# A change to a kernel

A Trainium2 kernel in raw Bass. Each change is traced through the code before it is run; then its result is given, and at the end why.

## The inputs

From the reference program:

~~~python
D_MODEL = 1024
BATCH = 1
SEQ = 256
DEPTH = 2
CHUNK = 64
Q_BLOCK = 128
A_HEADS = 8
A_HEAD_DIM = 64
A_WIDTH = A_HEADS * A_HEAD_DIM
IDX_HEADS = 8
IDX_DIM = 64
TOPK_MAX = 256
B_HEADS = 8
B_Q_LORA = 384
B_KV_LORA = 256
B_NOPE = 64
B_ROPE = 32
B_QK = B_NOPE + B_ROPE
B_V = 64
B_WIDTH = B_HEADS * B_V
ROPE_BASE = 10000.0
REL_BUCKETS = 32
REL_MAX_DIST = 128
D_FF = 2816
CONV_W = 3
EPS = 1e-6
IN_SIZES = (A_WIDTH, A_WIDTH, A_WIDTH,
            IDX_HEADS * IDX_DIM, IDX_DIM, IDX_HEADS,
            B_Q_LORA, B_KV_LORA, B_ROPE,
            D_MODEL, D_MODEL)
IN_COLS = 3 * A_WIDTH + IDX_HEADS * IDX_DIM + IDX_DIM + IDX_HEADS + B_Q_LORA + B_KV_LORA + B_ROPE + 2 * D_MODEL
DEPTH_2 = 1
CTX_LEN = 256
GRID_W = 64
H_A = 4
DK_A = 128
DV_A = 128
C_A = H_A * DV_A
SHORT_CONV = 5
H_B = 8
N_B = 64
C_B = H_B * N_B
LORA_W = 64
LORA_A = 64
LORA_G = 128
A_COLS = 4 * C_A + 4 * H_A
B_COLS = 3 * C_B + 2 * LORA_W + 2 * LORA_A + LORA_G
N_GROUPS = 4
EXPERTS_PER_GROUP = 8
def setup_inputs(seed=0):
    out = dict(first_inputs(seed))
    for name, value in second_inputs(seed + 1).items():
        if name != "x":
            out[name + "_2"] = value
    return out
def setup_inputs(seed=0):
    import zlib
    import numpy as np
    out = dict(_drawn_inputs(seed))
    spreads = {}
    factors = {'rel_bias': 2.832,
     'a_q_norm': 8.0,
     'a_k_norm': 6.389,
     'b_cq_norm': 8.0,
     'b_ckv_norm': 7.262,
     'b_q_norm': 8.0,
     'b_k_norm': 8.0,
     'b_gate': 8.0,
     'conv_b': 3.935,
     'c_ctx_2': 23.728,
     'ada_b_2': 6.837,
     'norm_mix_g_2': 5.797,
     'norm_ffn_g_2': 23.212,
     'gdn_a_log_2': 4.444,
     'gdn_onorm_g_2': 49.494,
     'rwkv_w2_2': 36.0,
     'rwkv_a0_2': 8.0,
     'rwkv_a2_2': 3.142,
     'rwkv_k_k_2': 53.176,
     'rwkv_k_a_2': 6.174,
     'rwkv_lnx_g_2': 64.0,
     'rwkv_lnx_b_2': 200.0,
     'router_grp_b_2': 200.0,
     'router_exp_b_2': 64.0,
     'ctx_2': 8.0,
     'rwkv_w0_2': 8.0}
    for name, (base, spread) in spreads.items():
        noise = np.random.default_rng([zlib.crc32(name.encode()), seed]).standard_normal(out[name].shape)
        drawn = base * np.exp(spread * noise) if base else spread * noise
        out[name] = __import__('jax').numpy.asarray(drawn.astype(out[name].dtype))
    for name, factor in factors.items():
        out[name] = (out[name] * factor).astype(out[name].dtype)
    return out
~~~

## The kernel

This version passes the check below. Parts that the changes do not touch are left out, as marked.

~~~python
import math
from contextlib import ExitStack
from itertools import chain, zip_longest
import concourse.bass as bass
import numpy as np
from concourse import mybir
ALU = mybir.AluOpType
ACT_F = mybir.ActivationFunctionType
AX = mybir.AxisListType.X
F32 = mybir.dt.float32
U8 = mybir.dt.uint8
P = 128
# ... lines 13 to 21 left out
ROPE = 32
# ... lines 23 to 35 left out
RH = 8
N_EXP = 32
CH = 64
# ... lines 39 to 56 left out
def offsets(parts):
    out, at = {}, 0
# ... lines 59 to 61 left out
    out["all"] = at
    return out
COL = offsets([(f"{n}{l}", w) for l in range(DEPTH) for n, w in (
    ("mix", KD), ("ffn", KD), ("aq", 1), ("ak", 1), ("cq", 3), ("ckv", 2), ("bq", 1), ("bk", 1),
    ("conv", 4 * 2 * FT))] + [("ada_b", 48), ("c", KD), ("cc", KD), ("mix2", KD), ("ffn2", KD), ("gconv", 60)])
ROW = offsets([("mu", B_COLS), ("w0", 1024), ("a0", 1024), ("k_k", 512), ("k_a", 512), ("r_k", 512),
               ("lnx_g", 512), ("lnx_b", 512), ("a_log", 8), ("dt", 8), ("onorm", 128), ("rb", 36), ("fin", D)])
K1 = offsets([("ident", P), ("cos", TT * 16), ("sin", TT * 16), ("hidden", TT * S), ("bucket", 2 * S - 1), ("flip", P)])
# ... lines 70 to 76 stand in the diff
def kept_row(n):
    return 4 * (n % 8) + 64 * (n // 8 % 2)
def constants():
    k1 = np.zeros((P, K1["all"]), np.float32)
    k1[:, K1["ident"]:K1["ident"] + P] = np.eye(P)
    k1[:, K1["flip"]:K1["flip"] + P] = np.eye(P)[::-1]
    half = ROPE // 2
    inv = np.float32(10000.0) ** (-np.arange(half, dtype=np.float32) / np.float32(half))
    ang = np.arange(S, dtype=np.float32)[:, None] * inv[None, :]
    for m in range(TT):
        k1[:, K1["cos"] + m * 16:K1["cos"] + m * 16 + 16] = np.cos(ang[m * P:(m + 1) * P])
        k1[:, K1["sin"] + m * 16:K1["sin"] + m * 16 + 16] = np.sin(ang[m * P:(m + 1) * P])
        tq = m * P + np.arange(P)
        ok = (np.arange(S)[None, :] // 64) <= (tq // 64)[:, None]
        k1[:, K1["hidden"] + m * S:K1["hidden"] + (m + 1) * S] = np.where(ok, 0.0, HIDDEN)
    rel = np.arange(-(S - 1), S)
# ... lines 93 to 96 left out
    k1[bucket, K1["bucket"] + np.arange(2 * S - 1)] = 1.0
    k2a = np.zeros((P, K2A["all"]), np.float32)
    k2 = np.zeros((P, K2["all"]), np.float32)
    s, t = np.arange(P)[:, None], np.arange(P)[None, :]
    i, j = np.arange(P)[:, None] % CH, np.arange(CH)[None, :]
    def put_a(name, a):
        k2a[:, K2A[name]:K2A[name] + a.shape[1]] = a
    def put(name, a):
        k2[:, K2[name]:K2[name] + a.shape[1]] = a
    put_a("shift", 0.5 * (np.abs(s - t) == 1) - 1.0 * (s == t))
    put_a("shift_n", 0.5 * ((s == 0) & (t == P - 1)))
    put_a("shift_p", 0.5 * ((s == P - 1) & (t == 0)))
    put("reset16", np.broadcast_to(1.0 * (np.arange(T2 * P) % 16 != 0), (P, T2 * P)))
    put("reset4", np.broadcast_to(1.0 * (np.arange(T2 * P // 16) % 4 != 0), (P, T2 * P // 16)))
    for d in range(2):
        before = (s < t) if d == 0 else (s > t)
# ... lines 113 to 116 left out
        put_a(f"cum{d}", 1.0 * incl - 1.0 * (early & same))
        put_a(f"cumx{d}", 1.0 * (before & same) - 1.0 * (early & same))
# ... lines 119 to 123 left out
        put_a(f"col3{d}", c3)
        near = (i < j) if d == 0 else (i > j)
        far = (i > j) if d == 0 else (i < j)
        put_a(f"strictT{d}", 1.0 * near)
        put_a(f"nstrictT{d}", -1.0 * near)
        put_a(f"inclT{d}", 1.0 * (near | (i == j)))
# ... lines 130 to 136 stand in the diff
    k3[:, K3["earlier"]:K3["earlier"] + P] = 1.0 * (s < t)
    k3[:, K3["iota"]:K3["iota"] + 512] = np.arange(512.0)
    k3[:, K3["slot"]:K3["slot"] + 1] = s
    k3[:, K3["skip"]:K3["skip"] + 8] = -1e6 * (s != kept_row(np.arange(8)))
    k3[:, K3["spare"]:K3["spare"] + 20] = np.where(s == kept_row(np.arange(20)), 2.0 * S + np.arange(20) % 16, 1e6)
    k3[:, K3["index"]:K3["index"] + 8] = np.arange(8.0)
    k3[:, K3["ones"]:K3["ones"] + P] = 1.0
    return k1, np.concatenate([k2a, k2, k3], 1)
# ... lines 145 to 152 left out
    def __init__(self, base, at=0):
        self.base, self.at = base, at
# ... lines 155 to 167 left out
def build(nc, stream, experts_in, experts_out, cols, rows, k1, k2, lora, x_in, ctx_in, rel_bias, out):
    sizes = slab_sizes()
    starts = np.concatenate([[0], np.cumsum(sizes)]).tolist()
    with ExitStack() as ctx:
# ... lines 172 to 178 left out
        cc = sb("columns", [P, COL["all"]])
# ... lines 180 to 211 left out
        def program(PE=None, DVE=None, ACT=None, POOL=None, SP=None):
# ... lines 213 to 262 left out
            def load_expert(g, mark=None):
# ... lines 264 to 266 left out
                full = expert_full[slot_of[g]] if w < N_EXP else extra_full[3 * ((w - N_EXP) // 2) + g % 3]
                slot = expert_slots[slot_of[g]]
                if w < N_EXP:
                    if SP:
                        if mark:
                            SP.wait_ge(done[mark[0]], mark[1])
                        if g % 3 < 2:
                            e = w + g % 3
                            SP.dma_start(slot, experts_in[P * e:P * e + P, :]).then_inc(full, 16)
                        else:
                            SP.dma_start(slot.rearrange("p (a b) -> p a b", a=2),
                                         experts_out[P * w:P * w + 2 * P, :].rearrange("(a p) b -> p a b", a=2))\
                                .then_inc(full, 16)
                elif POOL:
                    POOL.wait_ge(done[mark[0]], mark[1])
                    at = w - N_EXP
                    if g % 3 < 2:
                        row_ = bass.IndirectOffsetOnAxis(ap=rows_i[:, at + g % 3:at + g % 3 + 1], axis=0)
                        POOL.indirect_dma_start(out=slot, out_offset=None, in_=experts_in, in_offset=row_,
                                                bounds_check=N_EXP * P - 1, oob_is_err=False).then_inc(full, 16)
                    else:
                        for j in range(2):
                            row_ = bass.IndirectOffsetOnAxis(ap=rows_i[:, at + j:at + j + 1], axis=0)
                            POOL.indirect_dma_start(out=slot[:, 2 * D * j:2 * D * j + 2 * D], out_offset=None,
                                                    in_=experts_out, in_offset=row_,
                                                    bounds_check=N_EXP * P - 1, oob_is_err=False).then_inc(full, 16)
# ... lines 293 to 344 left out
            copy_act = lambda dst, src: nc.scalar.activation(dst, src, ACT_F.Copy)
            in_columns = lambda a: a.rearrange("p h n -> p (h n)")
            turn_blocks = lambda dst, src: nc.vector.transpose(in_columns(dst), in_columns(src))
            def pe_after(fn, *marks):
                if PE:
                    for who, n in marks:
                        PE.wait_ge(done[who], n)
                    fn().then_inc(pe_done, 1)
                c.pe += 1
                return "pe", c.pe
            def dve_after(fn, *marks):
                if DVE:
                    for who, n in marks:
                        DVE.wait_ge(done[who], n)
                    fn().then_inc(dve_done, 1)
                c.dve += 1
                return "dve", c.dve
            def act_after(fn, *marks):
                if ACT:
                    for who, n in marks:
                        ACT.wait_ge(done[who], n)
                    fn().then_inc(act_done, 1)
                c.act += 1
                return "act", c.act
            def pool_after(fn, *marks):
                if POOL:
                    for who, n in marks:
                        POOL.wait_ge(done[who], n)
                    fn().then_inc(pool_done, 1)
                c.pool += 1
                return "pool", c.pool
# ... lines 376 to 421 left out
            kc2 = get(3240)
# ... lines 423 to 437 left out
            def k2a(name, n=P, at=0):
                return kc2[:, K2A[name] + at:K2A[name] + at + n]
# ... lines 440 to 466 left out
            def modulation_products(j, b):
                g, part = divmod(j, 4)
# ... lines 469 to 505 left out
            def context_rows(mark):
                if SP:
                    SP.wait_ge(done[mark[0]], mark[1])
                    SP.dma_start(ctx_sb, ctx_in.rearrange("b (m p) d -> p (b m) d", p=P)).then_inc(ctx_full, 16)
                    SP.dma_start(kc2[:, 0:K2A["all"]], k2[:, 0:K2A["all"]]).then_inc(block2_full, 16)
# ... lines 511 to 1134 left out
            def project(T, s, w):
# ... lines 1136 to 1146 left out
                if b % 2:
                    part_mark[T, s] = out_act(b, lambda: copy_act(o, v), p)
                else:
                    part_mark[T, s] = out_dve(b, lambda: nc.vector.tensor_copy(o, v), p)
            def shift(s, seqs=(0, 1)):
                at = PARTS[s][0]
                for seq in seqs:
                    n = used_columns(s, seq)
                    both = []
                    for i in range(2):
# ... lines 1157 to 1159 left out
                        def products():
                            mm(bank[b][:, 0:n], k2a("shift"), bc[:, 2 * seq + i, at:at + n], start=True, stop=False)
                            return mm(bank[b][:, 0:n], k2a("shift_n" if i == 0 else "shift_p"),
# ... lines 1163 to 1205 left out
            chainmem = [get(4, RH, CH) for _ in range(2)]
# ... lines 1207 to 1211 left out
            rbs, rks, avs = [[get(RH, CH) for _ in range(2)] for _ in range(3)]
# ... lines 1213 to 1224 left out
            y = after_mu(TT, RH, CH)
            products_room = [pool_room, after_mu(512)]
            dcols = [[small(4, 3) for _ in range(2)] for _ in range(2)]
            bonus, bonus_add, rsk, stat = small(TT, RH), small(2, RH), small(T2, RH), small(4, RH)
# ... lines 1229 to 1244 left out
            for T in range(T2):
# ... lines 1246 to 1254 left out
                def low_out():
                    last = copy_act(flat(loT[:, T, :, :]), bank[b][:, 0:2 * P])
                    return copy_act(gT[:, T - 2, :], bank[b][:, 2 * P:3 * P]) if T >= 2 else last
# ... lines 1258 to 1271 left out
                    project(T, 2, w2)
                    if T == 3:
                        close_slab()
                    yield
                yield from shift(2)
            all4 = lambda a: a.unsqueeze(1).to_broadcast([P, 4, P])
# ... lines 1278 to 1283 stand in the diff
            def chain_unit(n, d):
                seq, step = divmod(n, 2)
                par, late = n % 2, seq == 1
                T = 2 * seq + (step if d == 0 else 1 - step)
                pr = pair[d]
                by_head = pr.rearrange("p g (i w n) -> p (g i) w n", i=4, w=2)
                by_chunk = pr.rearrange("p c (i w n) -> p c i w n", i=4, w=2)
                full = [pr[:, b, :].rearrange("p (h n) -> p h n", n=CH) for b in range(2)]
                X, Xt, Mt, Y, N0, Wt, U = Xs[d], Xts[d], Mts[d], Ys[d], N0s[d], Wts[d], Us[d]
                rb, rk, av, st, ak = rbs[d], rks[d], avs[d], states[d], Ys[d]
# ... lines 1294 to 1296 left out
                head_of = lambda q: 2 * (q % 4) + q // 4
                mask = lambda name: by8(k2a(f"{name}{d}", CH))
                ready, before = prepared[n, d], step_end.get((n - 1, d), (shifted[0], shifted[2]))
                first = 0 if d == 0 else 1
                def by_position(w, A, B):
                    for i in range(4):
                        for g, c_ in QUADS:
# ... lines 1304 to 1314 stand in the diff
                p = pe_after(key_products, *ready, *before)
                def key_masks():
                    last = tt(ak, by_head[:, :, 0, :], mask("strictT"), ALU.mult)
                    return tt(rk, by_head[:, :, 1, :], mask("inclT"), ALU.mult) if late else last
                m_keys = dve_after(key_masks, p)
                yield
                def turned_products():
                    last = by_position(0, bT, aT)
                    return by_position(1, bT, rT) if late else last
                p = pe_after(turned_products, m_keys)
                def turned_masks():
                    link(tt(Mt, by_head[:, :, 0, :], mask("nstrictT"), ALU.mult))
                    link(tt(Mt, Mt, by8(eye), ALU.add))
                    link(tt(Xt, Mt, mask("lv0T"), ALU.mult))
                    last = turn_blocks(X, Xt)
                    return tt(rb, by_head[:, :, 1, :], mask("inclT"), ALU.mult) if late else last
# ... lines 1331 to 1356 stand in the diff
                    for i in range(4):
                        for c_, g in QUADS:
                            q = 4 * g + i
                            last = mm(by_chunk[half[g], c_, i, 0, :], aa[half[c_], head_of(q), :], Xt[half[c_], q, :],
                                      start=True, stop=True)
                    return last
                p_wt = pe_after(keys_turned, m_xt)
                m_wt = act_after(lambda: copy_act(Wt, by_chunk[:, :, :, 0, :]), p_wt)
                yield
                moved = pr[:, 1, :].rearrange("p (w i n) -> p w i n", w=2, i=4)[:, 0, :, :]
                def state_values(c_):
                    for i in range(4):
                        for g in range(2):
                            h = 2 * i + g
                            last = mm(moved[half[g], i, :], kd[half[c_], h, :], v[half[c_], h, :], start=(i == 0), stop=False)
                    return last
                def values():
                    for q in range(RH):
                        for c_ in range(2):
                            mm(full[0][half[c_], q, :], Xt[half[c_], q, :], av[half[c_], head_of(q), :],
# ... lines 1377 to 1380 left out
                for c_ in (first, 1 - first):
                    hc = half[c_]
                    def correct(g):
                        for i in range(4):
                            last = mm(full[0][hc, 4 * g + i, :], Wt[half[g], c_, i, :], N0[half[g], c_, i, :],
# ... lines 1386 to 1390 left out
                    m_u = dve_after(lambda: nc.vector.tensor_copy(U[hc, :, :], full[0][hc, :, :]), p)
                    yield
                    def move():
                        if c_ != first:
                            state_values(c_)
                        for i in range(4):
                            for g in range(2):
                                last = mm(moved[half[g], i, :], bb[hc, 2 * i + g, :], U[hc, 4 * g + i, :],
# ... lines 1399 to 1409 left out
                if late:
                    def outputs():
                        for i in range(4):
                            for g in range(2):
                                q = 4 * g + i
                                for c_ in range(2):
                                    mm(by_head[half[c_], q, 0, :], rb[half[c_], q, :], U[half[c_], q, :],
                                       start=(i == 0), stop=False)
                                for c_ in range(2):
                                    last = mm(by_head[half[c_], q, 0, :], rk[half[c_], q, :], v[half[c_], head_of(q), :],
# ... lines 1420 to 1423 left out
                    def state_outputs():
                        for i in range(4):
                            for g, c_ in QUADS:
                                last = mm(by_head[half[c_], 4 * g + i, 0, :], rT[half[g], i, half[c_]],
                                          N0[half[g], c_, i, :], start=False, stop=(i == 3))
# ... lines 1429 to 1431 left out
                    o = by_head[:, :, 0, :].rearrange("p (g i) n -> p g i n", g=2)
                    if step == 0:
# ... lines 1434 to 1439 left out
            def prep_unit(n, d):
                seq, step = divmod(n, 2)
                par, late = n % 2, seq == 1
                T = 2 * seq + (step if d == 0 else 1 - step)
# ... lines 1444 to 1447 left out
                lo = half[d]
                room, free = prep_end.get(d, prep_start), step_end.get((n - 2, d), ())
# ... lines 1450 to 1454 left out
                p = pe_after(low_rank, *room)
                def unit_keys():
                    link(nc.gpsimd.tensor_tensor(kk, k, row("k_k"), ALU.mult))
                    return nc.gpsimd.tensor_tensor(heads(kk), heads(kk), rsk[:, T, :].unsqueeze(2).to_broadcast([P, RH, CH]),
                                                   ALU.mult)
                g_kk = pool_after(unit_keys, *room)
# ... lines 1461 to 1473 left out
                def running():
                    mm(b0[:, :], k2a(f"cum{d}"), lw, start=True, stop=True)
                    for i in range(4):
                        last = mm(b1[:, 3 * i:3 * i + 3], lw[:, P * i:P * i + P], k2a(f"col3{d}", 3), start=True, stop=True)
# ... lines 1478 to 1486 left out
                if late:
# ... lines 1488 to 1491 left out
                    g_bonus = (pool_after(bonus_fn, m_keys),)
# ... lines 1493 to 1503 left out
                p = pe_after(lambda: mm(b1[:, :], k2a(f"cumx{d}"), lw, start=True, stop=True), a_en)
# ... lines 1505 to 1527 left out
                a_at = act_after(lambda: copy_act(flat(aTs[par][d]), b1[:, :]), p)
                m_rt = ()
                if late:
                    m_rt = (act_after(lambda: copy_act(flat(rTs[par][d]), b0[:, :]), p),)
# ... lines 1532 to 1534 left out
                if late:
                    def bonus_sum():
                        if step == 0:
# ... lines 1538 to 1546 left out
                a_bt = act_after(lambda: copy_act(bTs[d], b0[:, :].rearrange("p (a b) -> p a b", a=4)), p, *used)
# ... lines 1548 to 1559 left out
            ntail = ROW["all"] - nrow
# ... lines 1561 to 1565 left out
            k2_again = Vk.rearrange("p a b c -> p (a b c)")[:, 0:K2["all"]]
# ... lines 1567 to 1573 left out
            rooms = [mid(6, RH, CH) for _ in range(3)]
# ... lines 1575 to 1579 left out
            rooms.append(mid(6, RH, CH))
# ... lines 1581 to 1591 left out
            if SP:
                for d in range(2):
                    SP.wait_ge(pe_done, step_end[2, d][0][1])
                SP.dma_start(rt_, rows[0:1, roff + nrow:roff + ROW["all"]].to_broadcast([P, ntail])).then_inc(tail_full, 16)
# ... lines 1596 to 1600 left out
                SP.dma_start(k2_again, k2[:, K2A["all"]:K2A["all"] + K2["all"]]).then_inc(tail_full, 16)
# ... lines 1602 to 1606 left out
            def finish_tile(m):
# ... lines 1608 to 1610 left out
                room = (lws[0], kks[0])[m]
# ... lines 1612 to 1624 left out
                def finish_y():
# ... lines 1626 to 1630 left out
                    link(tt(yf, yf, room, ALU.add))
                    return tt(yf, yf, bk_[:, :], ALU.mult)
                m_y = dve_after(finish_y, a_std, p)
# ... lines 1634 to 1639 left out
                p = pe_after(turn_y, m_y)
                def columns_out():
                    for i in range(4):
                        o = ybT[:, i, :].rearrange("p (r w) -> p w r", w=64)[:, 32 * m:32 * m + 32, :]
                        last = copy_act(o, bk_[:, P * i:P * i + P].rearrange("p (w r) -> p w r", r=4))
# ... lines 1645 to 1653 left out
            def project(j, w):
                nonlocal zz_mark
                i, b = CONV_ORDER[j], CONV_BANKS[j % 3]
                def products():
                    for n, (k, part) in enumerate(K_BACK):
                        if j == 0:
                            PE.wait_ge(u_back[part], 32 if part == 0 else 16)
# ... lines 1661 to 1670 left out
                if i < 12:
                    f = first_token(i) // S
                    out_of[i] = act_after(lambda: copy_act(
                        raw[:, i, f:2, 2:S + 2], bank[b][:, f * S:2 * S].rearrange("p (a b) -> p a b", b=S)), p, *rwkv_end)
                else:
                    out_of[i] = act_after(lambda: nc.scalar.activation(zz[:, i - 12, :], bank[b][:, :], ACT_F.Silu), p)
                    z4 = zz[:, i - 12, :].rearrange("p (h n) -> p h n", h=4)
                    zz_mark = pool_after(lambda: nc.gpsimd.tensor_tensor(z4, z4, tail("onorm", P).unsqueeze(1).to_broadcast([P, 4, P]),
                                                               ALU.mult), out_of[i])
            def taps(i):
# ... lines 1681 to 1691 left out
                def smooth():
                    here = slice(first_token(i), T2 * P)
# ... lines 1694 to 1719 left out
            def inverse_root(at):
                first = first_token(at) // P
                part = rs[:, first:T2, at:at + 4]
                m = dve_after(lambda: nc.vector.tensor_scalar(
                    part, bank[2 if at else 1][:, 8 * first:8 * T2].rearrange("p (t n) -> p t n", n=8)[:, :, at:at + 4], EPS, None, ALU.add),
                    summed[at + 3])
                a = act_after(lambda: nc.scalar.activation(part, part, ACT_F.Sqrt), m)
                yield
                yield dve_after(lambda: nc.vector.reciprocal(part, part), a)
            def gates():
# ... lines 1730 to 1769 left out
                for d, o in enumerate((bk4, bk5)):
                    p = pe_after(lambda: turn_rows(o, gt, d), m_gt)
                    turned.append(act_after(lambda: copy_act(gcr[0:4, d, :], o[0:4, :]), p))
                def running(d):
                    n, nb = T2 * P, T2 * P // 16
                    reset, reset_b = k2n("reset16", n)[0:4, :], k2n("reset4", nb)[0:4, :]
                    way = slice(None, None, 1 if d == 0 else -1)
# ... lines 1777 to 1783 left out
                    here, prev = (slice(1, 4), slice(0, 3)) if d == 0 else (slice(0, 3), slice(1, 4))
# ... lines 1785 to 1837 left out
                for d, o in enumerate((bk4, bk5)):
                    p = pe_after(lambda: turn_rows(o, bk, d), m_order)
                    gates_end.append(act_after(lambda: copy_act(btr[0:4, d, :], o[0:4, :]), p))
# ... lines 1841 to 1859 left out
                nc.gpsimd.memset(one_col, 1.0)
                for d in range(2):
                    last = nc.gpsimd.memset(Ss[d][0].rearrange("p b c -> p (b c)"), 0.0)
                return last
            pads = pool_after(pad_columns, *rwkv_end)
            if POOL:
                POOL.wait_ge(tail_full, 32)
            together([convolve()] + [finish_tile(m) for m in range(TT)] + [gates()], [])
            conv_end = [smoothed[11], *[finished[m] for m in range(TT)]]
# ... lines 1869 to 1877 stand in the diff
                return slice(P * T + CH * c_, P * T + CH * c_ + CH)
            def in_chunks(o, A, B):
                for q in range(RH):
                    for c_ in range(2):
                        last = mm(o[half[c_], q, :], A[half[c_], q, :], B[half[c_], q, :], start=True, stop=True)
                return last
            turned_tile, ready, z_done, oy_mark, stream_free, read_mark = {}, {}, {}, {}, {}, {}
            def turn_tiles():
# ... lines 1886 to 1888 left out
                for T in range(T2):
                    tk = slice(P * T, P * T + P)
# ... lines 1891 to 1898 left out
                    a_v = act_after(lambda: copy_act(cv[:, 8:12, tk], four(bv)), p)
# ... lines 1900 to 1903 left out
            beta_made, decayed = {}, {}
# ... lines 1905 to 1908 left out
            def spread_rows(units, *into):
                for q, d, h, T in units:
                    for o, src in into:
                        for c_ in range(2):
                            last = mm(o[half[c_], q, :], ident[0:4, h:h + 1].to_broadcast([4, CH]),
                                      src[0:4, d, tokens(T, c_)], start=True, stop=True)
                return last
            def differences(n, E, sums):
                link(tt(E, sums, wide64(gc_of[:, n, :, :]), ALU.subtract))
                return tt(eight(E), eight(E), both_ways("inclT"), ALU.mult)
            def decays_ahead(n):
                B = bank[2 * (n % 2) + 1].rearrange("p (q n) -> p q n", n=CH)
                X, Y, EB, E = [rooms[n][:, i, :, :] for i in (0, 3, 4, 5)]
# ... lines 1922 to 1925 left out
                p = pe_after(lambda: spread_rows(units_of(n), (B, gcr)), *beta_made[n - 2], *conv_end)
                def scaled_masks():
                    nc.gpsimd.tensor_tensor(eight(Y), both_ways("strictT"), unit_rk(n), ALU.mult)
                    return nc.gpsimd.tensor_tensor(eight(X), both_ways("inclT"), unit_rk(n), ALU.mult)
                g_masks = pool_after(scaled_masks, p, *conv_end)
                yield
                m_diff = dve_after(lambda: differences(n, E, B), p)
                a_exp = act_after(lambda: nc.scalar.activation(E, E, ACT_F.Exp), m_diff)
                yield
                p = pe_after(lambda: spread_rows(units_of(n), (B, btr)), m_diff)
                yield
                m_beta = dve_after(lambda: tt(EB, E, B, ALU.mult), a_exp, p)
                g_strict = pool_after(lambda: nc.gpsimd.tensor_tensor(eight(EB), eight(EB), eight(Y), ALU.mult),
                                      m_beta, g_masks)
                m_incl = dve_after(lambda: tt(eight(E), eight(E), eight(X), ALU.mult), m_beta, g_masks)
                decayed[n] = (m_diff, m_incl, g_strict)
            def inverse(n):
                late = n >= 2
# ... lines 1944 to 1949 stand in the diff
                    g_masks = pool_after(lambda: nc.gpsimd.tensor_tensor(eight(Y), both_ways("strictT"), unit_rk(n), ALU.mult),
                                         p, *conv_end)
                    m_diff = dve_after(lambda: differences(n, E, A), p)
                    yield
                    a_exp = act_after(lambda: nc.scalar.activation(E, E, ACT_F.Exp), m_diff)
                    m_beta = dve_after(lambda: tt(EB, E, B, ALU.mult), a_exp, p)
                    beta_made[n] = (m_diff, m_beta)
                else:
                    while n not in decayed:
                        yield
                    m_diff, m_beta, g_masks = decayed[n]
                def products():
                    for q, d, h, T in units:
                        for c_ in range(2):
                            k_ = cv[:, 4 + h, tokens(T, c_)]
                            last = mm(A[half[c_], q, :], k_, k_, start=True, stop=True)
                    if late:
                        for q, d, h, T in units:
                            for c_ in range(2):
                                last = mm(B[half[c_], q, :], cv[:, 4 + h, tokens(T, c_)], cv[:, h, tokens(T, c_)],
                                          start=True, stop=True)
                    return last
                p = pe_after(products, m_diff, *([m_beta] if late else []), *conv_end, *stream_free.get(n - 2, ()))
# ... lines 1973 to 1978 stand in the diff
                    last = tt(eight(Xt), eight(Mt), both_ways("lv0T"), ALU.mult)
                    link(last)
                    return turn_blocks(X, Xt)
                m_turned = dve_after(turned_system, p, g_strict)
                if late:
# ... lines 1984 to 2003 stand in the diff
                m_scaled = dve_after(scaled, p)
                yield
                while any(tile_of(n, d) not in turned_tile for d in range(2)):
                    yield
                def keys_turned():
                    for q, d, h, T in units:
                        for c_ in range(2):
                            last = mm((A, B)[c_][:, q, :], kt[half[c_], T, h, :], EB[half[c_], q, :], start=True, stop=True)
                    return last
                p = pe_after(keys_turned, m_scaled, *[mk for d in range(2) for mk in turned_tile[tile_of(n, d)]])
                def negated():
                    nc.scalar.activation(X, A, ACT_F.Copy, scale=-1.0)
                    return nc.scalar.activation(Mt, B, ACT_F.Copy, scale=-1.0)
# ... lines 2017 to 2021 left out
            def recur(n, d):
                late, T = n >= 2, tile_of(n, d)
                tk = slice(P * T, P * T + P)
                Vb, Sb = [bank[4 + 2 * d + i].rearrange("p (h n) -> p h n", h=4) for i in range(2)]
                Wt, XtB, QKt = rooms[n][:, 0:2, :, :], rooms[n][:, 3, :, :], rooms[n][:, 5, :, :]
                U = rooms[n][:, 3:5, :, :].rearrange("p d q n -> p d (q n)")[:, d, :].rearrange("p (h n) -> p h n", h=4)
# ... lines 2028 to 2030 left out
                def values():
                    for h in range(4):
                        for c_ in range(2):
                            last = mm(Vb[half[c_], h, :], XtB[half[c_], 4 * d + h, :], cv[half[c_], 8 + h, tk],
# ... lines 2035 to 2039 left out
                kept = []
                for ci, c_ in enumerate(order):
                    k, hc = 2 * n + ci, half[c_]
                    S_, Sn = Ss[d][k % 4], Ss[d][(k + 1) % 4]
                    more = k < 7
                    if more:
                        ge = gend[:, (2 * T + d) * 2 + c_, :].unsqueeze(2).to_broadcast([P, 4, P])
                        g_faded = pool_after(lambda: nc.gpsimd.tensor_tensor(Sn, S_, ge, ALU.mult), state_mark[k, d])
# ... lines 2048 to 2056 left out
                    if late:
                        kept.append(act_after(lambda: copy_act(U[hc, :, :], Vb[hc, :, :]), p, z_done[n, 0], z_done[n, 1],
# ... lines 2059 to 2068 left out
                read_mark[d] = kept
                if late:
                    Ob = bank[2 * (n % 2) + d].rearrange("p (h n) -> p h n", h=4)
                    o_ = oy[:, T - 2, :, :]
                    def inner():
                        for h in range(4):
                            for c_ in range(2):
                                last = mm(Ob[half[c_], h, :], QKt[half[c_], 4 * d + h, :], U[half[c_], h, :],
                                          start=True, stop=True)
                        return last
                    p = pe_after(inner, *kept, *stream_free[n])
# ... lines 2080 to 2084 left out
                    def outer():
                        for h in range(4):
                            for ci, c_ in enumerate(order):
                                last = mm(Ob[half[c_], h, :], cv[:, h, tokens(T, c_)], Ss[d][(2 * n + ci) % 4][:, h, :],
# ... lines 2089 to 2106 left out
            kc3 = get(K3["all"])
# ... lines 2108 to 2113 left out
            if SP:
                for who, n in gdn_end:
                    SP.wait_ge(done[who], n)
                SP.dma_start(kc3, k2[:, K2A["all"] + K2["all"]:]).then_inc(k3_full, 16)
# ... lines 2118 to 2136 left out
            def output_norm(m):
# ... lines 2138 to 2161 left out
                act_after(lambda: copy_act(yaT[:, :, P * m:P * m + P], bank[m][:, :].rearrange("p (i n) -> p i n", i=4)), p)
# ... lines 2163 to 2555 left out
            def expert_outputs(i):
                hT, Y, ob = hTs[i % 2], Ys[i % 2], 2 + 2 * (i % 2)
# ... lines 2558 to 2637 left out
            def last_rows(m):
# ... lines 2639 to 2648 left out
                m_x = dve_after(add_experts)
# ... lines 2650 to 2655 left out
                m_x = dve_after(add_late, m_x, late_sums[m])
# ... lines 2657 to 2692 left out
def pack(i):
# ... lines 2694 to 2699 left out
    for l in range(DEPTH):
# ... lines 2701 to 2703 left out
        part = lambda j: ada[2 * (j % 4):2 * (j % 4) + 2, :, j // 4].transpose(1, 0, 2).reshape(P, -1)
# ... lines 2705 to 2767 left out
~~~

## The check

Each version is built for the chip and then run in the instruction-level simulator with its race detector on. The run must end, and the outputs must be finite and agree with the reference within bounds. A version can fail by a data race, a semaphore race, a deadlock, NaN or inf, wrong values, a read of memory that it has not written, or a refusal by the build. The simulator fills memory that was never written with NaN and refuses most reads of bytes that still belong to an earlier tile.

## Change 1, to the kernel above

~~~diff
--- before.py
+++ after.py
@@ -70,7 +70,8 @@
 K2A = offsets([("shift", P), ("shift_n", P), ("shift_p", P), ("eye", CH)]
               + [(f"{n}{d}", w) for d in range(2) for n, w in (
                   ("cum", P), ("cumx", P), ("col3", 3), ("strictT", CH), ("nstrictT", CH), ("inclT", CH),
-                  ("lv0T", CH), ("lv1", CH), ("lv2", CH), ("lv3", CH), ("lv4", CH), ("lv5", CH))])
+                  ("lv0T", CH), ("lv1", CH // 2), ("lv2", CH // 2), ("lv3", CH // 2), ("lv4", CH // 2), ("lv5", CH // 2))]
+              + [("room", 5 * CH)])
 K2 = offsets([("reset16", T2 * P), ("reset4", T2 * P // 16), ("last0", P), ("last1", P)])
 K3 = offsets([("earlier", P), ("iota", 512), ("slot", 1), ("skip", 8), ("spare", 20), ("index", 8), ("ones", P)])
 NEXP_SLOT = 8
@@ -130,7 +131,8 @@
         part = lambda b: (i // b != j // b) & (i // (2 * b) == j // (2 * b))
         put_a(f"lv0T{d}", 1.0 * (i == j) - 1.0 * (part(1) & near))
         for level in range(1, LEVELS):
-            put_a(f"lv{level}{d}", 1.0 * (i == j) - 1.0 * (part(2 ** level) & far))
+            changed = np.arange(CH) // 2 ** level % 2 == d
+            put_a(f"lv{level}{d}", (1.0 * (i == j) - 1.0 * (part(2 ** level) & far))[:, changed])
         put(f"last{d}", 1.0 * ((s % CH == (CH - 1 if d == 0 else 0)) & same))
     put_a("eye", 1.0 * (i == j))
     k3 = np.zeros((P, K3["all"]), np.float32)
@@ -1278,6 +1280,7 @@
             half = [slice(0, CH), slice(CH, P)]
             QUADS = ((0, 0), (1, 1), (0, 1), (1, 0))
             by8 = lambda a: a.unsqueeze(1).to_broadcast([P, RH, CH])
+            by8_half = lambda a: a.unsqueeze(1).to_broadcast([P, RH, CH // 2])
             eye = k2a("eye", CH)
             exp_scale = math.exp(-0.5)
             keys_used, step_end, prepared, y_mark = {}, {}, {}, {}
@@ -1304,11 +1307,41 @@
                             last = mm(by_head[half[c_], 4 * g + i, w, :], A[half[g], i, half[c_]], B[half[g], i, half[c_]],
                                       start=True, stop=True)
                     return last
-                def in_chunk(o, A, B):
-                    for q in range(RH):
-                        for c_ in range(2):
-                            last = mm(o[half[c_], q, :], A[half[c_], q, :], B[half[c_], q, :], start=True, stop=True)
-                    return last
+                H2 = CH // 2
+                made, kept = slice(H2 * d, H2 * d + H2), slice(H2 * (1 - d), H2 * (1 - d) + H2)
+                apart = lambda a, level: a.rearrange("p q (n w b) -> p q n w b", w=2, b=2 ** level)[:, :, :, d, :]
+                rows_of = lambda a, level: a.rearrange("p q (n b) -> p q n b", b=2 ** level)
+                across = lambda q, c_: c_ if q < 4 else 1 - c_
+                def system_products(level):
+                    X_ = apart(X, level)
+                    for i in range(4):
+                        for q in (i, 4 + i):
+                            for c_ in range(2):
+                                last = mm(by_head[half[across(q, c_)], q, 0, 0:H2], Mt[half[c_], q, :], X_[half[c_], q, :, :],
+                                          start=True, stop=True)
+                    return last
+                def inverse_products():
+                    for i in range(4):
+                        for q in (i, 4 + i):
+                            for c_ in range(2):
+                                o = half[across(q, c_)]
+                                last = mm(by_head[o, q, 0, 0:H2], Xt[half[c_], q, :], Y[half[c_], q, made],
+                                          start=True, stop=True)
+                    return last
+                def turned_inverse():
+                    for i in range(4):
+                        for q in (i, 4 + i):
+                            for c_ in range(2):
+                                o = half[across(q, c_)]
+                                last = mm(by_head[o, q, 0, :], Y[half[c_], q, :], Xt[half[c_], q, :], start=True, stop=True)
+                    return last
+                def turn_across():
+                    for c_ in range(2):
+                        last = turn_blocks(Xt[half[1 - c_], 4:8, :], X[half[c_], 4:8, :])
+                    return last
+                def turn_inverse():
+                    turn_blocks(Xt[:, 0:4, :], X[:, 0:4, :])
+                    return turn_across()
                 def key_products():
                     last = by_position(0, kT, aT)
                     return by_position(1, kT, rT) if late else last
@@ -1331,26 +1364,29 @@
                 keys_used[n, d] = p
                 m_x = dve_after(turned_masks, p)
                 yield
+                m_xt = dve_after(turn_across, m_x)
                 def key_values():
                     for q in range(RH):
                         h = head_of(q)
                         for c_ in range(2):
-                            last = mm(full[1][half[c_], h, :], ak[half[c_], q, :], v[half[c_], h, :], start=True, stop=True)
+                            last = mm(by_head[half[c_], h, 1, :], ak[half[c_], q, :], v[half[c_], h, :],
+                                      start=True, stop=True)
                     return last
                 p_av = pe_after(key_values, m_x)
-                m_av = act_after(lambda: copy_act(av, full[1]), p_av)
-                m_xt = m_av
+                m_av = act_after(lambda: copy_act(av, by_head[:, :, 1, :]), p_av)
+                g_kept = pool_after(lambda: nc.gpsimd.tensor_copy(Y[:, :, kept], by8_half(eye[:, kept])), p_av)
                 for level in range(1, LEVELS):
-                    p = pe_after(lambda: in_chunk(full[0], Mt, X), m_x)
-                    m_y = dve_after(lambda: tt(Y, full[0], by8(k2a(f"lv{level}{d}", CH)), ALU.mult), p)
+                    p = pe_after(lambda: system_products(level), m_x, *([m_av] if level == 1 else []))
+                    m_y = dve_after(lambda: tt(rows_of(Y[:, :, made], level), rows_of(by_head[:, :, 0, 0:H2], level),
+                                               rows_of(by8_half(k2a(f"lv{level}{d}", H2)), level), ALU.mult), p)
                     yield
                     if level < LEVELS - 1:
-                        p = pe_after(lambda: in_chunk(full[0], Xt, Y), m_y, m_xt)
-                        m_x = act_after(lambda: copy_act(X, full[0]), p)
-                        m_xt = dve_after(lambda: turn_blocks(Xt, X), m_x)
+                        p = pe_after(inverse_products, m_y, m_xt)
+                        m_x = act_after(lambda: copy_act(apart(X, level), rows_of(by_head[:, :, 0, 0:H2], level)), p)
+                        m_xt = dve_after(turn_inverse, m_x)
                     else:
-                        p = pe_after(lambda: in_chunk(full[1], Y, Xt), m_y, m_xt)
-                        m_xt = act_after(lambda: copy_act(Xt, full[1]), p)
+                        p = pe_after(turned_inverse, m_y, m_xt, g_kept)
+                        m_xt = act_after(lambda: copy_act(Xt, by_head[:, :, 0, :]), p)
                     yield
                 m_n0 = dve_after(lambda: tt(N0[:, first, :, :], st, dcol[:, :, 0:1].to_broadcast([P, 4, CH]), ALU.mult), p)
                 def keys_turned():
@@ -1869,9 +1905,9 @@
             by_d = kc2[:, K2A["cum0"]:K2A["all"]].rearrange("p (d n) -> p d n", d=2)
             eight = lambda a: a.rearrange("p (d h) n -> p d h n", d=2)
             wide64 = lambda a: a.rearrange("p d h -> p (d h)").unsqueeze(2).to_broadcast([P, RH, CH])
-            def both_ways(name):
+            def both_ways(name, n=CH):
                 at = K2A[f"{name}0"] - K2A["cum0"]
-                return by_d[:, :, at:at + CH].unsqueeze(2).to_broadcast([P, 2, 4, CH])
+                return by_d[:, :, at:at + n].unsqueeze(2).to_broadcast([P, 2, 4, n])
             def tile_of(n, d):
                 return 2 * (n // 2) + (n % 2 if d == 0 else 1 - n % 2)
             def tokens(T, c_):
@@ -1944,6 +1980,26 @@
                 A, B = [bank[2 * (n % 2) + i].rearrange("p (q n) -> p q n", n=CH) for i in range(2)]
                 X, Mt, Xt, Y, EB, E = [rooms[n][:, i, :, :] for i in range(6)]
                 units = units_of(n)
+                H2 = CH // 2
+                flat_room = rooms[n].rearrange("p i q n -> p (i q n)")
+                def directions(i, step):
+                    at = RH * CH * i
+                    return flat_room[:, at:at + 2 * (4 * CH + step)].rearrange("p (d m) -> p d m", d=2)[:, :, 0:4 * CH]
+                made = directions(3, H2).rearrange("p d (h w b) -> p d h w b", w=2, b=H2)[:, :, :, 0, :]
+                def system_products(level):
+                    b = 2 ** level
+                    for q in range(RH):
+                        for c_ in range(2):
+                            x_ = X[half[c_], q, :].rearrange("p (r w b) -> p r w b", w=2, b=b)[:, :, q // 4, :]
+                            last = mm(A[half[c_], q, 0:H2], Mt[half[c_], q, :], x_, start=True, stop=True)
+                    return last
+                def inverse_products():
+                    for q in range(RH):
+                        for c_ in range(2):
+                            at = H2 * (q // 4)
+                            last = mm(A[half[c_], q, 0:H2], Xt[half[c_], q, :], Y[half[c_], q, at:at + H2],
+                                      start=True, stop=True)
+                    return last
                 if not late:
                     p = pe_after(lambda: spread_rows(units, (A, gcr), (B, btr)),
                                  *gates_end, *[finished[m] for m in range(TT)], out_of[CONV_ORDER[11]])
@@ -1973,6 +2029,12 @@
                 g_strict = g_masks if late else pool_after(
                     lambda: nc.gpsimd.tensor_tensor(eight(EB), eight(EB), eight(Y), ALU.mult), m_beta, g_masks)
                 yield
+                def kept_columns():
+                    for d in range(2):
+                        at = H2 * (1 - d)
+                        last = nc.gpsimd.tensor_copy(eight(Y)[:, d, :, at:at + H2],
+                                                     eye[:, at:at + H2].unsqueeze(1).to_broadcast([P, 4, H2]))
+                    return last
                 def turned_system():
                     link(tt(Mt, A, EB, ALU.mult))
                     link(tt(Mt, Mt, eye.unsqueeze(1).to_broadcast([P, RH, CH]), ALU.add))
@@ -1984,20 +2046,27 @@
                     dve_after(lambda: tt(E, B, E, ALU.mult), p)
                 yield
                 a_x = a_xt = m_turned
+                g_kept = pool_after(kept_columns, m_turned)
                 for level in range(1, LEVELS):
                     if level > 1:
                         yield
-                    p = pe_after(lambda: in_chunks(A, Mt, X), a_x, m_turned)
-                    m_y = dve_after(lambda: tt(eight(Y), eight(A), both_ways(f"lv{level}"), ALU.mult), p)
+                    p = pe_after(lambda: system_products(level), a_x, m_turned)
+                    m_y = dve_after(lambda: tt(made, eight(A)[:, :, :, 0:H2], both_ways(f"lv{level}", H2), ALU.mult), p)
                     yield
                     if level < LEVELS - 1:
-                        p = pe_after(lambda: in_chunks(A, Xt, Y), m_y, a_xt)
-                        a_x = act_after(lambda: copy_act(X, A), p)
+                        p = pe_after(inverse_products, m_y, a_xt)
+                        def changed_out():
+                            for d in range(2):
+                                b = 2 ** level
+                                x_ = eight(X)[:, d, :, :].rearrange("p h (r w b) -> p h r w b", w=2, b=b)[:, :, :, d, :]
+                                last = copy_act(x_, eight(A)[:, d, :, 0:H2].rearrange("p h (r b) -> p h r b", b=b))
+                            return last
+                        a_x = act_after(changed_out, p)
                         a_xt = dve_after(lambda: turn_blocks(Xt, X), a_x)
                     else:
                         while n + 2 in (2, 3) and n + 2 not in decayed:
                             yield
-                        p = pe_after(lambda: in_chunks(B, Y, Xt), m_y, a_xt, *decayed.get(n + 2, ()))
+                        p = pe_after(lambda: in_chunks(B, Y, Xt), m_y, a_xt, g_kept, *decayed.get(n + 2, ()))
                 def scaled():
                     link(tt(Y, B, wide64(beta_of[:, n, :, :]), ALU.mult))
                     return tt(EB, Y, wide64(egc_of[:, n, :, :]), ALU.mult)
~~~

### Trace

1. The hunks, in the diff's order.
   - `K2A`: `lv1`..`lv5` shrink from 64 to 32 columns for each direction, and one `("room", 5 * CH)` is appended after both directions.
   - `constants()`: only the columns `changed` are stored for levels 1 to 5.
   - `by8_half`: a broadcast to `[P, 8, 32]`.
   - `chain_unit` products: `in_chunk` is replaced by `system_products`, `inverse_products`, `turned_inverse`, `turn_across` and `turn_inverse`, on `pair[d]`, `X`, `Xt`, `Mt`, `Y`.
   - `chain_unit` loop: `key_values` goes to `by_head[..., 1, :]`; there is a new Pool copy `g_kept` and new waits on `m_av` and `g_kept`.
   - `both_ways`: a width argument.
   - `inverse`: compact products in bank `A`, the `made` view, `kept_columns` on Pool, and `changed_out` on ACT.

2. Mask mathematics. For d = 0, `far` is i > j, so a block pair has j in the first half of its 2b block: `j // b % 2 == 0 == d`. For d = 1, j is in the second half, value 1 = d. The dropped columns hold only the identity, so X does not change there. At level 5 (b = 32) the changed columns are 32d..32d+31, which is `made`, and the rest is `kept`, filled from `eye`. The arithmetic is sound.

3. Do the crossed halves in `chain_unit` come home? For q >= 4, `system_products` writes chunk c_ to half 1 - c_, so `Y` is crossed. `turn_across` gives `Xt[half[1 - c_], 4:8, :]` from `X[half[c_], 4:8, :]`, crossed too. `inverse_products` reads both at one half and crosses again, so the result lands at chunk c_'s own half of `X`. `Mt` and `X` stay uncrossed. `turned_inverse` reads crossed `Y` and `Xt` and writes uncrossed, so `keys_turned` finds `Xt[half[c_], q, :]` as before. Closed by `across`.

4. PSUM in `chain_unit`. Do two row tiles meet in one bank and quadrant? q < 4 is bank 0, row c_ to column half c_. q >= 4 is bank 1, row c_ to column half 1 - c_. Each bank and half is fed by one row tile inside these products. `key_values` uses row c_ to half c_ in both banks, which would differ in bank 1, but the level 1 product waits for `m_av`, which follows `p_av`. The Trainium skill's PSUM page warns of exactly this pair, and the wait separates it. The same wait keeps ACT's read of both banks away from the next PE writes. No start flag clears an open sum, since these products use `start=True, stop=True`.

5. `Y` is also `ak`. Could `g_kept` overwrite `ak` before it is read? It waits for `p_av`, the products that read `ak`. The first `m_y` waits for a later PE product, and matmuls complete in program order. `turned_inverse` waits for `g_kept`; the earlier levels read only `made`, disjoint columns. Closed.

6. `X` and `Xt` at level 1: `turn_across` waits for `m_x`, and its two instructions write disjoint halves. `inverse_products` waits for `m_xt`, and ACT writes `X` only after that. `turn_inverse` waits for the ACT mark. Each later overwrite follows a PE mark that waited for the readers. Closed.

7. Shapes. At level 1, `apart(X, 1)` is `[P, 8, 16, 2]` and `rows_of(by_head[:, :, 0, 0:H2], 1)` is `[P, 8, 16, 2]`; at level 3, `[P, 8, 4, 8]`; at level 5, `[P, 8, 1, 32]`. The moving operand has 32 elements against 32 output columns. Whether the builder minds a 3-D moving operand with a 2-D output is not settled by the printed lines.

8. Widths of `K2A`. Before, one direction is 128 + 128 + 3 + 4·64 + 5·64 = 835. After, it is 259 + 256 + 160 = 675. Total after `cum0`: 2·675 + 320 = 1670 = 2·835. So `K2A["all"]` stays at 448 + 1670 = 2118, and the DMA and the K2 and K3 offsets do not move.

9. Who relies on the distance between directions? `by_d = kc2[:, K2A["cum0"]:K2A["all"]].rearrange("p (d n) -> p d n", d=2)`. This splits 1670 columns into 835 each, while `K2A["cum1"] - K2A["cum0"]` is now 675. Direction 0 is right. Direction 1 of `both_ways` reads 160 columns too far. Is the room perhaps per direction, restoring 835? No: `+ [("room", 5 * CH)]` stands outside the comprehension over `d`, once at the end.

10. What direction 1 reads, as offsets within its own 675-column section (at + 160):
    - `strictT` (259) reads 419..482: half of `inclT1` and half of `lv0T1`.
    - `inclT` (387) reads 547..610: `lv21` and `lv31`.
    - `lv0T` (451) reads 611..674: `lv41` and `lv51`.
    - `lv1` (515) reads 675.., which is `room`; `lv5` (643) reads 803..834, still in `room`.

    `k2a` starts as zeros and `room` is never put, so those bytes are loaded zeros: no unwritten memory and no out-of-range access.

11. Consequence in `inverse(n)`. For q = 4..7, `m_y` multiplies by `both_ways(f"lv{level}", H2)` = 0, so `made` is zero and `changed_out` writes zeros into the changed columns of `X`, where the diagonal alone should be 1. `differences` also masks with level masks in place of `inclT`, and `Mt` takes wrong entries. All four units n of direction 1 are affected. `chain_unit` goes by name through `k2a(f"{name}{d}")` and is not.

12. The rest of `inverse`. `directions(3, H2)` puts d = 1 at 288 from the start of slot 3 of the flat room, so columns 32..63 of heads 4..7, last element 511 of that slot, inside it. `kept_columns` waits for `m_turned`, after EB's use of `Y`, and the last product waits for `g_kept`. `changed_out` is covered by its final mark. ACT reads `A` after `p`. No race here.

13. NaN or wrong values? With the wrong `inclT` mask some exponents of direction 1 lose their sign or their zero: mask 1 at row 8, column 32 keeps a difference over 24 tokens, whose exponential grows. Overflow needs an exponent above about 88, and the printed lines do not give the gate sizes. The zeroed level masks stop growth through the inversion. Wrong finite numbers are the likelier form, inf a smaller possibility.

14. Weighing: synchronisation, PSUM placement and the crossed halves hold. The certain fault, on every schedule, is the stride of 835 in `by_d` against a section of 675, which corrupts the backward direction of the second mixer's delta rule. Forecast: the run ends with values off the reference.

Verdict before the run: it gives wrong values (chance of passing: 4 in 100).

### Result

The version produced NaN or inf.

~~~text
NonfiniteError: dt.float32@arena_set+17309:[[40512, 128], [1, 512]]_acted has 1108 nonfinite elements, 1.690673828125%
~~~

## Why change 1 failed

Another version passed the same check. Against the failing version:

~~~diff
--- before.py
+++ after.py
@@ -1902,7 +1902,7 @@
                 POOL.wait_ge(tail_full, 32)
             together([convolve()] + [finish_tile(m) for m in range(TT)] + [gates()], [])
             conv_end = [smoothed[11], *[finished[m] for m in range(TT)]]
-            by_d = kc2[:, K2A["cum0"]:K2A["all"]].rearrange("p (d n) -> p d n", d=2)
+            by_d = kc2[:, K2A["cum0"]:K2A["room"]].rearrange("p (d n) -> p d n", d=2)
             eight = lambda a: a.rearrange("p (d h) n -> p d h n", d=2)
             wide64 = lambda a: a.rearrange("p d h -> p (d h)").unsqueeze(2).to_broadcast([P, RH, CH])
             def both_ways(name, n=CH):
~~~

The rule that decides the case is arithmetic in the code. `by_d = kc2[:, K2A["cum0"]:K2A["all"]]` with `d=2` splits 1670 columns into 835 each. After the change a direction takes 675, and `room` (320) stands once at the end. `both_ways` therefore reads direction 1 160 columns too far.

Its `inclT` (387..450) becomes 547..610: `lv21` and `lv31`. These hold +1 and -1. `differences` multiplies decay differences by them. At row 8, column 4, inside the allowed region, the value is -1, which reverses the exponent's sign. At row 8, column 32, outside it, +1 lets through a difference that the right mask zeroes. `nc.scalar.activation(E, E, ACT_F.Exp)` can then overflow.

The message fits: a ScalarE result of 128 by 512, the shape of `E`, with 1108 of 65536 elements nonfinite (1.69 %). It does not name the instruction, so this Exp is likely rather than certain.

Hunk 1 ends the slice at `K2A["room"]`: 1350 columns, 675 each, so every direction-1 mask is read from its own place. That is a cure. A chip would compute from the same wrong masks, so the result would be harmed there too (not run).

The trace in hindsight. Steps 9 and 10 found the cause. Step 13 chose the wrong symptom. It said "The zeroed level masks stop growth through the inversion", but the Exp comes before any level, so no later mask can prevent its overflow. Nor does a zero mask remove an inf, since 0 times inf is NaN.

Step 13 also examined only the +1 at row 8, column 32. It did not work out the -1 entries of `lv21`: stored columns 4 to 7 carry -1 in rows 8 to 11, which turns decays into growth.

It called the gate sizes unknown without weighing the printed factor `'gdn_a_log_2': 4.444`. The drawn base values are left out, so overflow was strongly suggested rather than provable. Step 14 then forecast wrong finite values without setting that against an exponential taken with the wrong sign. The recounted widths 835, 675 and 2118 hold. The trace named no second fault.

To carry over. When a packed constant table changes width, recompute every view that splits it evenly against the new section stride. If a displaced mask feeds an Exp, work out the sign it gives the exponent before choosing between wrong values and inf.
